# Retention, S5 and memory-attention mixer followed by a PEER expert layer

A Trainium2 kernel in raw Bass, and a series of changes to it. Each change is traced through the code, then its result is given.

The program runs in stages; the changes' stage, `build_hidden`, computes the hidden values of 128 expert chunks and the routing weights of 1024 tokens. Per chunk, the sync engine loads `u_in`, GpSimd splits it into BF16 `u_hi` and `u_lo`, TensorE multiplies them with `xh` and `xl` into `hid_ps`, and ScalarE applies the GELU and stores `g_out`, all with two buffers. During the first 64 chunks, VectorE makes one selection pass per token block: it finds the top 16 pairs per head, ScalarE applies the exponential, TensorE transposes `crow` and `wrow` into `w_ps[0]`, and ScalarE copies the result to `codeT` and `wT`. During the last 64 chunks, VectorE builds one-hot tiles in `hot`, TensorE multiplies them into the four `w_ps` banks, and ScalarE gathers them in `wbuf` for storing. Counting semaphores order everything, several with a starting increment that stands for buffers free at the beginning.

## The inputs

The reference program's inputs, by name, type and shape:

~~~text
x: float32 [1, 1024, 1024]
mem: float32 [1, 256, 1024]
positions: int32 [1, 1024]
norm_mix: float32 [1, 1024]
w_in: float32 [1, 1024, 5632]
norm_mem: float32 [1, 1024]
w_mem_kv: float32 [1, 1024, 512]
s5_a_re: float32 [1, 16, 64]
s5_a_im: float32 [1, 16, 64]
s5_log_dt: float32 [1, 16]
s5_b_re: float32 [1, 16, 64, 16]
s5_b_im: float32 [1, 16, 64, 16]
s5_c_re: float32 [1, 16, 16, 64]
s5_c_im: float32 [1, 16, 16, 64]
s5_d: float32 [1, 256]
s5_w_glu: float32 [1, 256, 512]
w_branch_ret: float32 [1, 512, 1024]
w_branch_s5: float32 [1, 256, 1024]
w_branch_mem: float32 [1, 256, 1024]
w_out: float32 [1, 1024, 1024]
norm_ffn: float32 [1, 1024]
peer_w_q: float32 [1, 1024, 2048]
peer_keys: float32 [1, 8, 2, 128, 128]
peer_u: float32 [1, 16384, 1024]
peer_v: float32 [1, 16384, 1024]
norm_final: float32 [1024]
~~~

## The kernel

This version passes the check below. Parts that the changes do not touch are left out, as marked.

~~~python
import math
from contextlib import ExitStack
import numpy as np
import concourse.bass as bass
from concourse import mybir
F32 = mybir.dt.float32
BF16 = mybir.dt.bfloat16
I32 = mybir.dt.int32
U32 = mybir.dt.uint32
ALU = mybir.AluOpType
ACT = mybir.ActivationFunctionType
AX = mybir.AxisListType
P = 128
SEQ, D = 1024, 1024
TB = SEQ // P
KD = D // P
MEM = 256
EPS = 1e-6
HALF = 512
RH, RD = 4, 128
S5T = 8
MH, MD = 4, 64
Q0, K0, V0, G0, U0, GATE0 = 0, 512, 1024, 1536, 2048, 2560
MAGIC = 12582912.0
TWO_PI_HI, TWO_PI_MID, TWO_PI_LO = 6.28125, 0.0019350051879882812, 3.0199159819e-07
PI_BELOW = 3.1415925
GAMMA = [1.0 - 2.0 ** (-5.0 - h) for h in range(RH)]
def constants():
# ... lines 29 to 36 left out
    rows = [np.eye(P), decay.reshape(P, RH * P), kfac, qfac, np.tile(inv, (P, 1)),
            np.tile(np.arange(P, dtype=np.float64), (P, 1)),
            np.tile(np.arange(50, dtype=np.float64), (P, 1))]
    return np.ascontiguousarray(np.concatenate(rows, 1).astype(np.float32))
C_ID, C_DEC, C_KF, C_QF, C_INV, C_IOTA, C_IOTA50 = 0, 128, 640, 644, 648, 712, 840
C_COLS = 890
# ... lines 43 to 92 left out
MAIN = ("z", "qk", "vg", "gate")
OWN_BANK = ("bu", "y")
def build_mixer(nc, ins, h_sb, mem_map):
# ... lines 96 to 105 left out
    def sb(region, name, shape, dt=F32):
        size = int(np.prod(shape[1:])) * (2 if dt == BF16 else 4)
        off = at[region]
        at[region] = off + (size + 31) // 32 * 32
        assert at[region] <= mem_map[region] + mem_map[region + "_size"], (region, name, at[region] - mem_map[region])
        return nc.alloc_sbuf_tensor_at(name, shape, dt, offset=off)
    def sem(name):
        return ctx.enter_context(nc.semaphore(name))
    con = sb("const", "con", [P, C_COLS])
    small = sb("const", "small", [P, 40, 8])
    gains = sb("const", "gains", [P, 2, KD])
    stat = sb("const", "stat", [P, 64])
    nT = sb("nt", "nT", [P, KD, SEQ])
    wring = [sb("w", f"w{i}", [P, KD, HALF]) for i in range(3)]
    zT = sb("zt", "zT", [P, 4, SEQ])
    memT = sb("ret", "memT", [P, KD, MEM])
    mem_x = sb("ret", "mem_x", [P, 2, D])
    at["ret"] = mem_map["ret"]
    retT = sb("ret", "retT", [P, RH, SEQ])
    bbT = sb("s5c", "bbT", [P, 2, S5T, P])
    cT = sb("s5c", "cT", [P, 2, S5T, P])
# ... lines 127 to 130 left out
    at["wbr"] = mem_map["wbr"]
    tab = sb("wbr", "tab", [P, 2, SEQ])
    prod = sb("wbr", "prod", [P, 4, HALF])
    ysc = sb("wbr", "ysc", [P, 2, 2, HALF])
# ... lines 135 to 155 left out
    at["tmp"] = mem_map["tmp"]
    merT_lo = sb("tmp", "merT_lo", [P, 4, SEQ])
    gp = sb("tmp", "gp", [P, 2, HALF])
    xr = sb("tmp", "xr", [P, 2, HALF])
    at["zt"] = mem_map["zt"]
    merT_hi = sb("zt", "merT_hi", [P, 4, SEQ])
    sg = sb("sg", "sg", [P, 2, HALF])
    rt = sb("sg", "rt", [P, 4, 256])
    main_ps = [ctx.enter_context(nc.psum_tensor(f"main{i}", [P, HALF], F32)) for i in range(2)]
    misc_ps = [ctx.enter_context(nc.psum_tensor(f"misc{i}", [P, HALF], F32)) for i in range(2)]
    bu_ps = [ctx.enter_context(nc.psum_tensor(f"bu{i}", [P, HALF], F32)) for i in range(2)]
    p_ps = bu_ps
    y_ps = [ctx.enter_context(nc.psum_tensor(f"y{i}", [P, HALF], F32)) for i in range(2)]
    x_in = [sem(f"x_in{i}") for i in range(TB)]
    con_in = sem("con_in")
    par_in = sem("par_in")
    b_in = sem("b_in")
    c_in = sem("c_in")
# ... lines 174 to 216 left out
    for n, (k, _, _) in enumerate(loads):
        per[n % 3] += 2 if k in ("qk", "vg") else 1
        WCOUNT.append(per[n % 3])
    def done_by_pe(eng, step):
        if step[0] in MAIN:
            eng.wait_ge(main_full, main_no[step] + 1)
        else:
            eng.wait_ge(misc_full, misc_no[step] + 1)
    SC = {"ct": 0, "ln": 1}
    block = ctx.enter_context(nc.Block())
# ... lines 227 to 274 left out
    def _(pool):
        for k, name in ((S_ARE, "s5_a_re"), (S_AIM, "s5_a_im"), (S_LDT, "s5_log_dt"), (S_D, "s5_d")):
            n = ins[name].shape[1]
            pool.dma_start(small[:, k, 0:n], ins[name]).then_inc(par_in, 16)
        pool.dma_start(small[:, S_POSI, :].bitcast(I32), ins["positions"]).then_inc(par_in, 16)
        for k, name in enumerate(("norm_mix", "norm_mem")):
            pool.dma_start(gains[:, k, :], ins[name]).then_inc(par_in, 16)
        pool.dma_start(mem_x[:, :, :], ins["mem"].rearrange("(b p) n -> p b n", p=P)).then_inc(mem_in, 16)
        for k, name in enumerate(("s5_b_re", "s5_b_im")):
# ... lines 284 to 288 left out
        def link(i):
            nonlocal chain
            i.then_inc(pchain, 1)
            chain += 1
            pool.wait_ge(pchain, chain)
# ... lines 294 to 299 left out
        def rotate(hp, tb):
# ... lines 301 to 306 left out
            dst = qkr[:, :].rearrange("p (h c d) -> p h c d", h=4, c=2)
            cos = rope[:, 0, tb, :].unsqueeze(1).to_broadcast([P, 4, 64])
            sin = rope[:, 1, tb, :].unsqueeze(1).to_broadcast([P, 4, 64])
            t = [rt[:, i, :].rearrange("p (h d) -> p h d", h=4) for i in range(4)]
            pool.tensor_tensor(t[0], src[:, :, 0, :], cos, ALU.mult)
# ... lines 312 to 317 left out
            if n >= 2:
                done_by_pe(pool, ("mix", *divmod(n - 2, TB)))
            kf = con[:, C_KF + 2 * hp:C_KF + 2 * hp + 2].unsqueeze(2).to_broadcast([P, 2, P])
            pool.tensor_tensor(kdec[:, n % 2, :].rearrange("p (h d) -> p h d", h=2),
                               qkr[:, 256:512].rearrange("p (h d) -> p h d", h=2), kf,
# ... lines 323 to 331 left out
        def normed(hp, tb):
# ... lines 333 to 338 left out
            link(pool.tensor_tensor(g.rearrange("p (h d) -> p h d", h=2), g.rearrange("p (h d) -> p h d", h=2),
                                    s3.unsqueeze(2).to_broadcast([P, 2, P]), ALU.mult))
            pool.tensor_tensor(ret[:, :], ret[:, :], g, ALU.mult).then_inc(ret_done, 1)
        for s in steps:
# ... lines 343 to 354 left out
    def _(act):
        chain = 0
        def link(i):
            nonlocal chain
            i.then_inc(achain, 1)
            chain += 1
            act.wait_ge(achain, chain)
# ... lines 362 to 371 left out
        for m in range(2):
            act.wait_ge(sq_done, TB + m - 1)
            squares(TB + m, mem_x[:, m, :])
        act.wait_ge(par_in, 16 * 7)
        sm = lambda k: small[:, k, :]
        act.activation(sm(S_DT), sm(S_LDT), ACT.Exp).then_inc(lam_ready, 1)
# ... lines 378 to 634 left out
    def _(dve):
        chain = 0
        def link(i):
            nonlocal chain
            i.then_inc(dchain, 1)
            chain += 1
            dve.wait_ge(dchain, chain)
# ... lines 642 to 655 left out
        for m in range(2):
            dve.wait_ge(rs_done, TB + m + 1)
            ts(mem_x[:, m, :], mem_x[:, m, :], stat[:, 24 + m:25 + m], None, ALU.mult).then_inc(n_ready, 1)
        dve.wait_ge(par_in, 16 * 7)
        dve.wait_ge(con_in, 16)
        for s in [s for s in steps if s[0] in ("xturn", "mturn")]:
# ... lines 662 to 664 left out
            dst = (nT if s[0] == "xturn" else memT)[:, 4 * kh:4 * kh + 4, b * P:(b + 1) * P]
            g = gains[:, 0 if s[0] == "xturn" else 1, 4 * kh:4 * kh + 4].unsqueeze(2).to_broadcast([P, 4, P])
            tt(dst, misc_ps[n % 2][:, :].rearrange("p (k t) -> p k t", k=4), g, ALU.mult).then_inc(misc_out, 1)
        dve.wait_ge(lam_ready, 1)
# ... lines 669 to 673 left out
        tmp = prod[:, 1, :].rearrange("p (b f) -> p b f", b=TB)
        inv = con[:, C_INV:C_INV + 64].unsqueeze(1).to_broadcast([P, TB, 64])
        pos = sm(S_POS).unsqueeze(2).to_broadcast([P, TB, 64])
        link(tt(ang, pos, inv, ALU.mult))
        reduced(rope[:, 1, :, :], rope[:, 0, :, :], ang, tmp).then_inc(rope_ready, 1)
# ... lines 679 to 694 left out
        dve.wait_ge(b_in, 32)
        cr = sm(S_CR).unsqueeze(2).to_broadcast([P, S5T, P])
        ci = sm(S_CI).unsqueeze(2).to_broadcast([P, S5T, P])
        big = wbig[:, :, :]
        tt(bbuf[:, 0, :, :], bsrc[:, 0, :, :], cr, ALU.mult)
# ... lines 700 to 706 left out
        def tables(st):
# ... lines 708 to 715 left out
            n = 1
            while n < SEQ:
                tmp_c, tmp_s = prod[:, 0, 0:n], prod[:, 1, 0:n]
                ts(tmp_c, sn_t[:, 0:n], sn, None, ALU.mult)
                link(ts(tmp_s, c[:, 0:n], sn, None, ALU.mult))
                stt(c[:, n:2 * n], c[:, 0:n], cn, tmp_c, ALU.mult, ALU.subtract)
                link(stt(sn_t[:, n:2 * n], sn_t[:, 0:n], cn, tmp_s, ALU.mult, ALU.add))
                if 2 * n < SEQ:
                    tt(t2[:, 0:1], sn, sn, ALU.mult)
                    link(tt(t2[:, 1:2], cn, sn, ALU.mult))
# ... lines 726 to 732 left out
        for s in steps:
# ... lines 734 to 765 left out
            elif k == "mix":
# ... lines 767 to 771 left out
                ps = misc_ps[misc_no[s] % 2]
                qf = con[:, C_QF + 2 * hp:C_QF + 2 * hp + 2].unsqueeze(2).to_broadcast([P, 2, P])
                tt(ret[:, :].rearrange("p (h d) -> p h d", h=2), ps[:, 0:256].rearrange("p (h d) -> p h d", h=2), qf,
                   ALU.mult)
# ... lines 776 to 792 left out
            elif k == "ascore":
# ... lines 794 to 798 left out
                tt(psc[:, :].rearrange("p (h m) -> p h m", h=2), ps,
                   stat[:, 52:54].unsqueeze(2).to_broadcast([P, 2, MEM]), ALU.subtract).then_inc(misc_out, 1)
            elif k == "aturn":
                _, tb, mp = s
# ... lines 803 to 806 left out
            elif k == "amix":
                n = misc_no[s]
                dve.wait_ge(misc_full, n + 1)
                tt(mo[:, :].rearrange("p (h d) -> p h d", h=2), misc_ps[n % 2][:, 0:P].rearrange("p (h d) -> p h d", h=2),
                   stat[:, 56:58].unsqueeze(2).to_broadcast([P, 2, MD]), ALU.mult).then_inc(misc_out, 1)
            elif k == "aflip":
                _, tb, mp = s
                copy_out(s, zT[:, 2 + mp, tb * P:(tb + 1) * P], P)
            elif k == "bu":
# ... lines 816 to 828 left out
                if st:
                    dve.wait_ge(y_full, 2 * (st - 1) + hf + 1)
                mag = small[:, S_MAG, st:st + 1].to_broadcast([P, HALF])
                for c2 in range(2):
                    init = 0.0 if hf == 0 else small[:, S_CN + c2, 1:2]
# ... lines 834 to 895 left out
PH, PK, NK = 8, 16, 128
HC = 2 * PH
PAIRS = [(0, 1, 16), (1, 1, 8), (2, 1, 5), (3, 1, 4), (4, 1, 3), (5, 3, 2), (8, 8, 1)]
NCAND = sum(na * nb for _, na, nb in PAIRS)
NEG = -3.0e38
CH = NK
GT = 16
WT = 64
CG = 4
def build_scores(nc, ins, h_sb, xh, xl, s_sb, mem_map):
# ... lines 906 to 913 left out
    def sem(name):
        return ctx.enter_context(nc.semaphore(name))
    ident = sb("const", "ident2", [P, P])
    gain = sb("const", "gain2", [P, KD])
    stat = sb("const", "stat2", [P, 64])
    xnT = sb("xnt", "xnT", [P, KD, SEQ])
    wq = [sb("wq", f"wq{i}", [P, KD, 256]) for i in range(2)]
    keys = sb("keys", "keys", [P, HC, NK])
    qT = sb("qt", "qT", [P, 2, SEQ])
    xn = nc.alloc_sbuf_tensor_at("xn", [P, 2, D], F32, offset=mem_map["s"])
    junk = nc.alloc_sbuf_tensor_at("junk2", [P, 2, D], F32, offset=mem_map["s"] + 8192)
    main_ps = [ctx.enter_context(nc.psum_tensor(f"q_ps{i}", [P, HALF], F32)) for i in range(2)]
    misc_ps = [ctx.enter_context(nc.psum_tensor(f"t_ps{i}", [P, HALF], F32)) for i in range(2)]
    par_in, keys_in = sem("par2_in"), sem("keys_in")
    wq_in = [sem(f"wq_in{i}") for i in range(2)]
    sq_done, rs_done, xn_ready = sem("sq2_done"), sem("rs2_done"), sem("xn_ready")
# ... lines 930 to 937 left out
    def _(sp):
        sp.dma_start(ident[:, :], ins["consts"][:, 0:P]).then_inc(par_in, 16)
        sp.dma_start(gain[:, :], ins["norm_ffn"]).then_inc(par_in, 16)
        w = ins["peer_w_q"].rearrange("(k p) n -> p k n", p=P)
        for n in range(HC // 2):
            if n >= 2:
                sp.wait_ge(q_full, 4 * (n - 1))
            sp.dma_start(wq[n % 2][:, :, :], w[:, :, n * 256:(n + 1) * 256]).then_inc(wq_in[n % 2], 16)
            if n == 0:
                sp.dma_start(keys[:, :, :], ins["peer_keys"]).then_inc(keys_in, 16)
    @block.gpsimd
    def _(pool):
        pool.memset(stat[:, 32:33], -0.5).then_inc(half_set, 1)
        pool.wait_ge(half_set, 1)
        for tb in range(TB):
            pool.wait_ge(sq_done, tb + 1)
            pool.tensor_scalar(stat[:, tb:tb + 1], stat[:, tb:tb + 1], 1.0 / D, EPS, ALU.mult, ALU.add).then_inc(pstep, 1)
            pool.wait_ge(pstep, tb + 1)
            pool.tensor_tensor(stat[:, 16 + tb:17 + tb], stat[:, tb:tb + 1], stat[:, 32:33], ALU.pow).then_inc(rs_done, 1)
        for n, (tb, kh) in enumerate(turns):
            pool.wait_ge(hi_done, n + 1)
            part = (slice(None), slice(4 * kh, 4 * kh + 4), slice(tb * P, (tb + 1) * P))
            pool.tensor_tensor(xl[part], xnT[part], xh[part], ALU.subtract).then_inc(lo_done, 1)
    @block.scalar
    def _(act):
        for tb in range(TB):
            if tb >= 2:
                act.wait_ge(sq_done, tb - 1)
            act.activation(junk[:, tb % 2, :], h_sb[:, tb, :], ACT.Square, accum_out=stat[:, tb:tb + 1]).then_inc(sq_done, 1)
        for n, (tb, kh) in enumerate(turns):
            act.wait_ge(turned_out, n + 1)
            part = (slice(None), slice(4 * kh, 4 * kh + 4), slice(tb * P, (tb + 1) * P))
            act.activation(xh[part], xnT[part], ACT.Copy).then_inc(hi_done, 1)
        for hc in range(HC):
            for hf in range(2):
                n = 2 * hc + hf
                act.wait_ge(q_full, n + 1)
                if hc >= 2:
                    act.wait_ge(s_full, 2 * (hc - 1))
                act.activation(qT[:, hc % 2, hf * HALF:(hf + 1) * HALF], main_ps[n % 2][:, :], ACT.Copy).then_inc(q_out, 1)
    @block.tensor
    def _(pe):
        pe.wait_ge(par_in, 32)
        for n, (tb, kh) in enumerate(turns):
            pe.wait_ge(xn_ready, tb + 1)
            if n >= 2:
                pe.wait_ge(turned_out, n - 1)
            for i in range(4):
                mm = pe.transpose(misc_ps[n % 2][:, i * P:(i + 1) * P],
                                  xn[:, tb % 2, (4 * kh + i) * P:(4 * kh + i + 1) * P], ident[:, :])
            mm.then_inc(turned, 1)
        def scores(hc):
            pe.wait_ge(keys_in, 16)
            for g in range(2):
                n = 2 * hc + g
                if n >= 2:
                    pe.wait_ge(s_out, n - 1)
                else:
                    pe.wait_ge(turned_out, 2 * TB)
                pe.wait_ge(q_out, 2 * hc + g + 1)
                for i in range(4):
                    tb = 4 * g + i
                    mm = pe.matmul(misc_ps[n % 2][:, i * P:(i + 1) * P], qT[:, hc % 2, tb * P:(tb + 1) * P],
                                   keys[:, hc, :], start=True, stop=True)
                mm.then_inc(s_full, 1)
        for hc in range(HC):
            for hf in range(2):
                n = 2 * hc + hf
                pe.wait_ge(wq_in[hc // 2 % 2], 16 * (hc // 4 + 1))
                pe.wait_ge(turned_out, 8 * hf + 8)
                if n >= 2:
                    pe.wait_ge(q_out, n - 1)
                for kd in range(KD):
                    mm = pe.matmul(main_ps[n % 2][:, :], wq[hc // 2 % 2][:, kd, (hc % 2) * P:(hc % 2 + 1) * P],
                                   xnT[:, kd, hf * HALF:(hf + 1) * HALF], start=kd == 0, stop=kd == KD - 1)
                mm.then_inc(q_full, 1)
            if hc:
                scores(hc - 1)
        scores(HC - 1)
    @block.vector
    def _(dve):
        dve.wait_ge(par_in, 32)
        def norm(tb):
            dve.wait_ge(rs_done, tb + 1)
            if tb >= 2:
                dve.wait_ge(turned, 2 * (tb - 1))
            dve.tensor_scalar(xn[:, tb % 2, :], h_sb[:, tb, :], stat[:, 16 + tb:17 + tb], None, ALU.mult).then_inc(xn_ready, 1)
        norm(0)
        for n, (tb, kh) in enumerate(turns):
            if kh == 0 and tb + 1 < TB:
                norm(tb + 1)
            dve.wait_ge(turned, n + 1)
            dve.tensor_tensor(xnT[:, 4 * kh:4 * kh + 4, tb * P:(tb + 1) * P],
                              misc_ps[n % 2][:, :].rearrange("p (k t) -> p k t", k=4),
                              gain[:, 4 * kh:4 * kh + 4].unsqueeze(2).to_broadcast([P, 4, P]),
                              ALU.mult).then_inc(turned_out, 1)
        for hc in range(HC):
            for g in range(2):
                n = 2 * hc + g
                dve.wait_ge(s_full, n + 1)
                dve.tensor_copy(s_sb[:, 4 * g:4 * g + 4, hc, :],
                                misc_ps[n % 2][:, :].rearrange("p (b n) -> p b n", b=4)).then_inc(s_out, 1)
    ctx.close()
def build_hidden(nc, ins, xh, xl, s_sb, g_dram, w_dram, mem_map):
    ctx = ExitStack()
    at = dict(mem_map)
    def sb(region, name, shape, dt=F32):
        size = int(np.prod(shape[1:])) * (2 if dt == BF16 else 4)
        off = at[region]
        at[region] = off + (size + 31) // 32 * 32
        assert at[region] <= mem_map[region] + mem_map[region + "_size"], (region, name)
        return nc.alloc_sbuf_tensor_at(name, shape, dt, offset=off)
    def sem(name):
        return ctx.enter_context(nc.semaphore(name))
    con = sb("const", "con3", [P, C_COLS - C_IOTA])
    ident = sb("const", "ident3", [P, P])
    iota = sb("const", "iota_bf", [P, P], BF16)
    iota50 = con[:, C_IOTA50 - C_IOTA:C_IOTA50 - C_IOTA + NCAND]
    u_in = [sb("u", f"u_in{i}", [P, KD, P]) for i in range(2)]
    u_hi = [sb("u", f"u_hi{i}", [P, KD, P], BF16) for i in range(2)]
    u_lo = [sb("u", f"u_lo{i}", [P, KD, P], BF16) for i in range(2)]
    g_out = [sb("g", f"g_out{i}", [P, SEQ]) for i in range(2)]
    codeT = sb("sel", "codeT", [P, SEQ])
    rowT = sb("sel", "rowT", [P, SEQ])
    wT = sb("sel", "wT", [P, SEQ])
    whT = sb("sel", "whT", [P, SEQ])
    sc = sb("hot", "sc", [P, HC, NK])
    top = sb("hot", "top", [P, HC, PK])
    topi = sb("hot", "topi", [P, HC, PK], U32)
    topf = sb("hot", "topf", [P, HC, PK])
    cand = sb("hot", "cand", [P, PH, NCAND])
    code = sb("hot", "code", [P, PH, NCAND])
    fin = sb("hot", "fin", [P, PH, PK])
    posi = sb("hot", "posi", [P, PH, PK], U32)
    posf = sb("hot", "posf", [P, PH, PK])
    wrow = sb("hot", "wrow", [P, PH, PK])
    crow = sb("hot", "crow", [P, PH, PK])
    wsum = sb("hot", "wsum", [P, 2, PH])
    match = sb("hot", "match", [P, 2, PK, NCAND])
    at["hot"] = mem_map["hot"]
    hot = [[sb("hot", f"hot_{n}{i}", [P, GT, P], BF16) for n in ("ihi", "ilo", "j")] for i in range(2)]
    wbuf = [nc.alloc_sbuf_tensor_at(f"wbuf{i}", [P, NK, WT], F32, offset=mem_map["s"] + i * NK * WT * 4) for i in range(2)]
    hid_ps = [ctx.enter_context(nc.psum_tensor(f"hid_ps{i}", [P, 2, HALF], F32)) for i in range(2)]
    w_ps = [ctx.enter_context(nc.psum_tensor(f"w_ps{i}", [P, HALF], F32)) for i in range(4)]
    one = sb("const", "one", [P, KD])
    par_in, iota_ready, one_ready = sem("par3_in"), sem("iota_ready"), sem("one_ready")
    u_loaded = [sem(f"u_loaded{i}") for i in range(2)]
    u_cast, u_ready = sem("u_cast"), sem("u_ready")
    hid_full, hid_out = sem("hid_full"), sem("hid_out")
    g_stored = [sem(f"g_stored{i}") for i in range(2)]
    w_stored = [sem(f"w_stored{i}") for i in range(2)]
    fin_ready, exp_ready = sem("fin_ready"), sem("fin_exp")
    sel_ready, sel_turned, sel_out = sem("sel_ready"), sem("sel_turned"), sem("sel_out")
    hot_ready, w_full, w_out = sem("hot_ready"), sem("w_full"), sem("w_out")
    step = sem("dve_step3")
    SEL = CH // 2 // TB
    block = ctx.enter_context(nc.Block())
    @block.sync
    def _(sp):
        sp.dma_start(con[:, :], ins["consts"][:, C_IOTA:C_COLS]).then_inc(par_in, 16)
        sp.dma_start(ident[:, :], ins["consts"][:, 0:P]).then_inc(par_in, 16)
        with sp.Fori(0, CH // 2) as i:
            for u in range(2):
                sp.wait_ge(u_ready, 2 * i + u + 1)
                sp.dma_start(u_in[u][:, :, :], ins["peer_u"][2 * i + u]).then_inc(u_loaded[u], 16)
    @block.gpsimd
    def _(pool):
        pool.sem_inc(u_ready, 2)
        pool.memset(one[:, :], 1.0).then_inc(one_ready, 1)
        pool.wait_ge(one_ready, 1)
        with pool.Fori(0, CH // 2) as i:
            for u in range(2):
                pool.wait_ge(u_loaded[u], 16 * i + 16)
                pool.wait_ge(hid_full, 2 * i + u + 1)
                pool.tensor_tensor(u_hi[u][:, :, :], u_in[u][:, :, :],
                                   one[:, :].unsqueeze(2).to_broadcast([P, KD, P]), ALU.mult).then_inc(u_cast, 1)
                pool.wait_ge(u_cast, 2 * i + u + 1)
                pool.tensor_tensor(u_lo[u][:, :, :], u_in[u][:, :, :], u_hi[u][:, :, :],
                                   ALU.subtract).then_inc(u_ready, 1)
    @block.scalar
    def _(act):
        act.sem_inc(hid_out, 2)
        act.sem_inc(w_out, 4)
        act.sem_inc(sel_out, 1)
        for i in range(2):
            act.sem_inc(g_stored[i], 16)
            act.sem_inc(w_stored[i], 16)
        def gelu(c, pair, u):
            act.wait_ge(hid_full, c + 3)
            act.wait_ge(g_stored[u], 16 * pair + 16)
            act.activation(g_out[u][:, :], hid_ps[u][:, :, :].rearrange("p a b -> p (a b)"),
                           ACT.Gelu_apprx_tanh).then_inc(hid_out, 1)
            act.wait_ge(hid_out, c + 3)
            act.dma_start(g_dram[c], g_out[u][:, :]).then_inc(g_stored[u], 16)
        with act.Fori(0, TB) as tb:
            for v in range(SEL):
                gelu(tb * SEL + v, tb * (SEL // 2) + v // 2, v % 2)
                if v == SEL - 2:
                    act.wait_ge(fin_ready, tb + 1)
                    act.activation(wrow[:, :, :], wrow[:, :, :], ACT.Exp).then_inc(exp_ready, 1)
            act.wait_ge(sel_turned, tb + 2)
            act.activation(codeT[:, bass.ts(tb, P)], w_ps[0][:, 0:P], ACT.Copy)
            act.activation(wT[:, bass.ts(tb, P)], w_ps[0][:, P:2 * P], ACT.Copy).then_inc(sel_out, 1)
        with act.Fori(0, CH // 2 // 8) as it:
            for v in range(8):
                gelu(CH // 2 + 8 * it + v, CH // 4 + 4 * it + v // 2, v % 2)
                b = v // 4
                if v % 4 == 0:
                    act.wait_ge(w_stored[b], 16 * it + 16)
                for k in range(4):
                    act.wait_ge(w_full, 8 + 4 * (8 * it + v) + k + 1)
                    t0 = GT * (v % 4) + 4 * k
                    act.activation(wbuf[b][:, :, t0:t0 + 4],
                                   w_ps[k][:, :].rearrange("p (t j) -> p j t", t=4), ACT.Copy).then_inc(w_out, 1)
                if v % 4 == 3:
                    act.wait_ge(w_out, 4 + 4 * (8 * it + v) + 4)
                    act.dma_start(w_dram[2 * it + b], wbuf[b][:, :, :]).then_inc(w_stored[b], 16)
        for i in range(2):
            act.wait_ge(g_stored[i], 16 + 16 * (CH // 2))
            act.wait_ge(w_stored[i], 16 + 16 * (SEQ // WT // 2))
    @block.tensor
    def _(pe):
        pe.sem_inc(hid_full, 2)
        pe.sem_inc(w_full, 8)
        pe.sem_inc(sel_turned, 1)
        pe.wait_ge(par_in, 32)
        def hidden(c, u):
            pe.wait_ge(u_ready, c + 3)
            pe.wait_ge(hid_out, c + 1)
            for hf in range(2):
                cols = slice(hf * HALF, (hf + 1) * HALF)
                for kd in range(KD):
                    pe.matmul(hid_ps[u][:, hf, :], u_hi[u][:, kd, :], xh[:, kd, cols], start=kd == 0, stop=False)
                    pe.matmul(hid_ps[u][:, hf, :], u_hi[u][:, kd, :], xl[:, kd, cols], start=False, stop=False)
                    mm = pe.matmul(hid_ps[u][:, hf, :], u_lo[u][:, kd, :], xh[:, kd, cols], start=False,
                                   stop=kd == KD - 1)
            mm.then_inc(hid_full, 1)
        with pe.Fori(0, TB) as tb:
            for v in range(SEL):
                hidden(tb * SEL + v, v % 2)
            pe.wait_ge(sel_ready, tb + 1)
            pe.wait_ge(sel_out, tb + 1)
            pe.transpose(w_ps[0][:, 0:P], crow[:, :, :].rearrange("p h k -> p (h k)"), ident[:, :])
            pe.transpose(w_ps[0][:, P:2 * P], wrow[:, :, :].rearrange("p h k -> p (h k)"),
                         ident[:, :]).then_inc(sel_turned, 1)
        pe.wait_ge(sel_out, TB + 1)
        with pe.Fori(0, CH // 2 // 8) as it:
            for v in range(8):
                hidden(CH // 2 + 8 * it + v, v % 2)
                g = 8 * it + v
                hi, lo, hj = hot[v % 2]
                pe.wait_ge(hot_ready, g + 1)
                for k in range(4):
                    pe.wait_ge(w_out, 4 * g + k + 1)
                    for i in range(4):
                        t = 4 * k + i
                        dst = w_ps[k][:, i * P:(i + 1) * P]
                        pe.matmul(dst, hi[:, t, :], hj[:, t, :], start=True, stop=False)
                        mm = pe.matmul(dst, lo[:, t, :], hj[:, t, :], start=False, stop=True)
                    mm.then_inc(w_full, 1)
    @block.vector
    def _(dve):
        tt, ts = dve.tensor_tensor, dve.tensor_scalar
        dve.wait_ge(par_in, 32)
        dve.tensor_copy(iota[:, :], con[:, 0:P]).then_inc(iota_ready, 1)
        with dve.Fori(0, TB) as tb:
            n = 0
            def link(i):
                nonlocal n
                i.then_inc(step, 1)
                n += 1
                dve.wait_ge(step, n)
            def top16(src, vals, idx, rows):
                for r in rows:
                    i = dve.max(vals[:, r, 0:8], src[:, r, :])
                link(i)
                for r in rows:
                    i = dve.max_index(idx[:, r, 0:8], vals[:, r, 0:8], src[:, r, :])
                link(i)
                for r in rows:
                    i = dve.match_replace(src[:, r, :], vals[:, r, 0:8], src[:, r, :], NEG)
                link(i)
                for r in rows:
                    i = dve.max(vals[:, r, 8:16], src[:, r, :])
                link(i)
                for r in rows:
                    i = dve.max_index(idx[:, r, 8:16], vals[:, r, 8:16], src[:, r, :])
                link(i)
            link(dve.tensor_copy(sc[:, :, :], s_sb[:, bass.ds(tb, 1), :, :].rearrange("p o h n -> p (o h) n")))
            top16(sc, top, topi, range(HC))
            link(dve.tensor_copy(topf[:, :, :], topi[:, :, :]))
            v4 = top[:, :, :].rearrange("p (h c) k -> p h c k", c=2)
            i4 = topf[:, :, :].rearrange("p (h c) k -> p h c k", c=2)
            link(ts(i4[:, :, 0, :], i4[:, :, 0, :], float(NK), None, ALU.mult))
            dve.wait_ge(sel_turned, tb + 1)
            off = 0
            for a, na, nb in PAIRS:
                for dst, src in ((cand, v4), (code, i4)):
                    out = dst[:, :, off:off + na * nb].rearrange("p h (a b) -> p h a b", a=na)
                    x = src[:, :, 0, a:a + na].unsqueeze(3).to_broadcast([P, PH, na, nb])
                    y = src[:, :, 1, 0:nb].unsqueeze(2).to_broadcast([P, PH, na, nb])
                    i = tt(out, x, y, ALU.add)
                off += na * nb
            link(i)
            top16(cand, fin, posi, range(PH))
            tt(wrow[:, :, :], fin[:, :, :], fin[:, :, 0:1].to_broadcast([P, PH, PK]), ALU.subtract).then_inc(fin_ready, 1)
            link(dve.tensor_copy(posf[:, :, :], posi[:, :, :]))
            for h in range(0, PH, 2):
                link(tt(match[:, :, :, :], posf[:, h:h + 2, :].unsqueeze(3).to_broadcast([P, 2, PK, NCAND]),
                        iota50.unsqueeze(1).unsqueeze(1).to_broadcast([P, 2, PK, NCAND]), ALU.is_equal))
                link(tt(match[:, :, :, :], match[:, :, :, :],
                        code[:, h:h + 2, :].unsqueeze(2).to_broadcast([P, 2, PK, NCAND]), ALU.mult))
                link(dve.tensor_reduce(crow[:, h:h + 2, :], match[:, :, :, :], AX.X, ALU.add))
            dve.wait_ge(exp_ready, tb + 1)
            link(dve.tensor_reduce(wsum[:, 0, :], wrow[:, :, :], AX.X, ALU.add))
            link(dve.reciprocal(wsum[:, 1, :], wsum[:, 0, :]))
            dve.sem_clear(step)
            tt(wrow[:, :, :], wrow[:, :, :], wsum[:, 1, :].unsqueeze(2).to_broadcast([P, PH, PK]),
               ALU.mult).then_inc(sel_ready, 1)
        dve.wait_ge(sel_out, TB + 1)
        base = [0]
        def link(i):
            i.then_inc(step, 1)
            base[0] += 1
            dve.wait_ge(step, base[0])
        link(ts(rowT[:, :], codeT[:, :], 1.0 / NK, -(NK - 1) / (2.0 * NK), ALU.mult, ALU.add))
        link(ts(rowT[:, :], rowT[:, :], MAGIC, None, ALU.add))
        link(ts(rowT[:, :], rowT[:, :], -MAGIC, None, ALU.add))
        link(dve.scalar_tensor_tensor(codeT[:, :], rowT[:, :], -float(NK), codeT[:, :], ALU.mult, ALU.add))
        half = hot[0][0][:, 0:8, :].rearrange("p a b -> p (a b)")
        link(dve.tensor_copy(half, wT[:, :]))
        link(dve.tensor_copy(whT[:, :], half))
        link(tt(wT[:, :], wT[:, :], whT[:, :], ALU.subtract))
        with dve.Fori(0, CH // 2 // 2) as q:
            for b in range(2):
                hi, lo, hj = hot[b]
                dve.wait_ge(w_full, 4 * (2 * q + b) + 4)
                for i in range(GT):
                    t = (2 * q + b) * GT + i
                    at_t = lambda x: x[:, bass.ds(t, 1)]
                    ts(hi[:, i, :], iota[:, :], at_t(rowT), at_t(whT), ALU.is_equal, ALU.mult)
                    ts(lo[:, i, :], iota[:, :], at_t(rowT), at_t(wT), ALU.is_equal, ALU.mult)
                    last = ts(hj[:, i, :], iota[:, :], at_t(codeT), None, ALU.is_equal)
                last.then_inc(hot_ready, 1)
    ctx.close()
def build_output(nc, ins, h_sb, g_dram, w_dram, out, mem_map):
    ctx = ExitStack()
    at = dict(mem_map)
    def sb(region, name, shape, dt=F32):
        size = int(np.prod(shape[1:])) * (2 if dt == BF16 else 4)
        off = at[region]
        at[region] = off + (size + 31) // 32 * 32
        assert at[region] <= mem_map[region] + mem_map[region + "_size"], (region, name)
        return nc.alloc_sbuf_tensor_at(name, shape, dt, offset=off)
    def sem(name):
        return ctx.enter_context(nc.semaphore(name))
    stat = sb("const", "stat4", [P, 64])
    gain = sb("const", "gain4", [P, D])
    NW = SEQ // WT
    w_sb = [sb("b", f"w_sb{i}", [P, NW, CG, WT]) for i in range(2)]
    g_sb = [sb("b", f"g_sb{i}", [P, CG, SEQ]) for i in range(2)]
    v_sb = [sb("b", f"v_sb{i}", [P, CG, D]) for i in range(2)]
    a_hi, a_lo, v_hi, v_lo = ([sb("b", f"{n}{i}", [P, CG, SEQ], BF16) for i in range(2)]
                              for n in ("a_hi", "a_lo", "v_hi", "v_lo"))
    ps = [ctx.enter_context(nc.psum_tensor(f"o_ps{i}", [P, HALF], F32)) for i in range(8)]
    gain_in = sem("gain4_in")
    loaded = [sem(f"gwv_loaded{i}") for i in range(2)]
    act_made = sem("act_made")
    ahi_made, alo_made = sem("ahi_made"), sem("alo_made")
    vhi_made, vlo_made = sem("vhi_made"), sem("vlo_made")
    o_full, o_out = sem("o_full"), sem("o_out")
    sq_done, rs_done, y_ready = sem("sq4_done"), sem("rs4_done"), sem("y_ready")
    half_set, pstep, dstep = sem("half_set4"), sem("pool_step4"), sem("dve_step4")
    stored = sem("y_stored")
    NG = CH // CG
    TILES = 2 * TB
    block = ctx.enter_context(nc.Block())
    @block.sync
    def _(sp):
        sp.dma_start(gain[:, :], ins["norm_final"].partition_broadcast(P)).then_inc(gain_in, 16)
        with sp.Fori(0, NG // 2) as i:
            for b in range(2):
                q = 2 * i + b
                sp.wait_ge(alo_made, CG * q + CG)
                sp.wait_ge(vlo_made, CG * q + CG)
                sp.dma_start(v_sb[b][:, :, :], ins["peer_v"][bass.ds(CG * q, CG)].rearrange("c p n -> p c n")).then_inc(loaded[b], 16)
                sp.dma_start(g_sb[b][:, :, :], g_dram[bass.ds(CG * q, CG)].rearrange("c p n -> p c n")).then_inc(loaded[b], 16)
                sp.dma_start(w_sb[b][:, :, :, :].rearrange("p g c t -> p g (c t)"),
                             w_dram[:, :, bass.ds(CG * q, CG), :].rearrange("g p c t -> p g (c t)")).then_inc(loaded[b], 16)
        for tb in range(TB):
            sp.wait_ge(y_ready, tb + 1)
            sp.dma_start(out[tb * P:(tb + 1) * P, :], h_sb[:, tb, :]).then_inc(stored, 16)
        sp.wait_ge(stored, 16 * TB)
    @block.gpsimd
    def _(pool):
        pool.sem_inc(vlo_made, 2 * CG)
        pool.memset(stat[:, 32:33], -0.5).then_inc(half_set, 1)
        pool.wait_ge(half_set, 1)
        with pool.Fori(0, NG // 2) as i:
            for b in range(2):
                q = 2 * i + b
                for c in range(CG):
                    pool.wait_ge(vhi_made, CG * q + c + 1)
                    pool.tensor_tensor(v_lo[b][:, c, :], v_sb[b][:, c, :], v_hi[b][:, c, :],
                                       ALU.subtract).then_inc(vlo_made, 1)
        for tb in range(TB):
            pool.wait_ge(sq_done, tb + 1)
            pool.tensor_scalar(stat[:, tb:tb + 1], stat[:, tb:tb + 1], 1.0 / D, EPS, ALU.mult, ALU.add).then_inc(pstep, 1)
            pool.wait_ge(pstep, tb + 1)
            pool.tensor_tensor(stat[:, 16 + tb:17 + tb], stat[:, tb:tb + 1], stat[:, 32:33], ALU.pow).then_inc(rs_done, 1)
    @block.scalar
    def _(act):
        with act.Fori(0, NG // 2) as i:
            for b in range(2):
                q = 2 * i + b
                act.wait_ge(loaded[b], 48 * i + 48)
                act.wait_ge(o_full, TILES * q + TILES)
                for c in range(CG):
                    act.activation(v_hi[b][:, c, :], v_sb[b][:, c, :], ACT.Copy).then_inc(vhi_made, 1)
                for c in range(CG):
                    act.wait_ge(act_made, CG * q + c + 1)
                    act.activation(a_hi[b][:, c, :], g_sb[b][:, c, :], ACT.Copy).then_inc(ahi_made, 1)
        for tb in range(TB):
            act.wait_ge(o_out, 8 + (NG - 1) * TILES + 2 * tb + 2)
            if tb == 0:
                act.wait_ge(o_full, TILES * NG + 2 * TILES)
            if tb >= 4:
                act.wait_ge(sq_done, tb - 3)
            act.activation(v_sb[0][:, tb % 4, :], h_sb[:, tb, :], ACT.Square, accum_out=stat[:, tb:tb + 1]).then_inc(sq_done, 1)
    @block.tensor
    def _(pe):
        pe.sem_inc(o_full, 2 * TILES)
        with pe.Fori(0, NG // 2) as i:
            for b in range(2):
                q = 2 * i + b
                pe.wait_ge(vlo_made, CG * q + 3 * CG)
                pe.wait_ge(alo_made, CG * q + 3 * CG)
                for n in range(TILES):
                    tb, hf = divmod(n, 2)
                    tok, col = slice(tb * P, (tb + 1) * P), slice(hf * HALF, (hf + 1) * HALF)
                    pe.wait_ge(o_out, TILES * q + n + 1)
                    bank = ps[n % 8][:, :]
                    for c in range(CG):
                        pe.matmul(bank, a_hi[b][:, c, tok], v_hi[b][:, c, col], start=c == 0, stop=False)
                        pe.matmul(bank, a_hi[b][:, c, tok], v_lo[b][:, c, col], start=False, stop=False)
                        mm = pe.matmul(bank, a_lo[b][:, c, tok], v_hi[b][:, c, col], start=False, stop=c == CG - 1)
                    mm.then_inc(o_full, 1)
    @block.vector
    def _(dve):
        dve.sem_inc(o_out, 8)
        dve.sem_inc(alo_made, 2 * CG)
        def activations(q, i, b):
            dve.wait_ge(loaded[b], 48 * i + 48)
            dve.wait_ge(o_full, TILES * q + TILES)
            for c in range(CG):
                g = g_sb[b][:, c, :].rearrange("p (g t) -> p g t", g=NW)
                dve.tensor_tensor(g, g, w_sb[b][:, :, c, :], ALU.mult).then_inc(act_made, 1)
            for c in range(CG):
                dve.wait_ge(ahi_made, CG * q + c + 1)
                dve.tensor_tensor(a_lo[b][:, c, :], g_sb[b][:, c, :], a_hi[b][:, c, :], ALU.subtract).then_inc(alo_made, 1)
        def join(q, tiles):
            for n in tiles:
                tb, hf = divmod(n, 2)
                acc = h_sb[:, tb, hf * HALF:(hf + 1) * HALF]
                dve.wait_ge(o_full, TILES * q + 2 * TILES + n + 1)
                dve.tensor_tensor(acc, acc, ps[n % 8][:, :], ALU.add).then_inc(o_out, 1)
        activations(0, 0, 0)
        with dve.Fori(0, NG // 2 - 1) as i:
            activations(2 * i + 1, i, 1)
            join(2 * i, range(TILES))
            activations(2 * i + 2, i + 1, 0)
            join(2 * i + 1, range(TILES))
        activations(NG - 1, NG // 2 - 1, 1)
        join(NG - 2, range(TILES))
        join(NG - 1, range(TILES))
        dve.wait_ge(gain_in, 16)
        for tb in range(TB):
            dve.wait_ge(rs_done, tb + 1)
            dve.scalar_tensor_tensor(h_sb[:, tb, :], h_sb[:, tb, :], stat[:, 16 + tb:17 + tb], gain[:, :],
                                     ALU.mult, ALU.mult).then_inc(y_ready, 1)
    ctx.close()
BASE = 16512
# ... lines 1420 to 1426 left out
MIX_MAP = regions(("const", 5.75), ("nt", 32), ("w", 48), ("zt", 16), ("ret", 16), ("s5c", 20),
                  ("wbr", 32), ("tmp", 30), ("sg", 8))
SCORE_MAP = regions(("const", 5.75), ("nt", 32), ("xhl", 32), ("s", 64), ("xnt", 32), ("wq", 16),
                    ("keys", 8), ("qt", 8))
HIDDEN_MAP = regions(("const", 5.75), ("nt", 32), ("xhl", 32), ("s", 64), ("u", 16), ("g", 8),
                     ("sel", 16), ("hot", 24))
OUT_MAP = regions(("const", 5.75), ("nt", 32), ("b", 160))
def build_program(nc, ins, out):
    h_sb = nc.alloc_sbuf_tensor_at("h", [P, TB, D], F32, offset=MIX_MAP["nt"])
    xh = nc.alloc_sbuf_tensor_at("xh", [P, KD, SEQ], BF16, offset=SCORE_MAP["xhl"])
    xl = nc.alloc_sbuf_tensor_at("xl", [P, KD, SEQ], BF16, offset=SCORE_MAP["xhl"] + KD * SEQ * 2)
    s_sb = nc.alloc_sbuf_tensor_at("scores", [P, TB, HC, NK], F32, offset=SCORE_MAP["s"])
    g_dram = nc.dram_tensor("g_scratch", [CH, P, SEQ], F32).ap()
    w_dram = nc.dram_tensor("w_scratch", [SEQ // WT, P, NK, WT], F32).ap()
# ... lines 1441 to 1471 left out
def kernel(**inputs):
# ... lines 1473 to 1476 left out
    ins = {n: nc.dram_tensor("in_" + n, v.shape, mybir.dt.from_np(v.dtype), kind="ExternalInput").ap()
           for n, v in arrays.items()}
    out = nc.dram_tensor("out", [SEQ, D], F32, kind="ExternalOutput").ap()
    build_program(nc, ins, out)
    r = run_bass_kernel_spmd(nc, [{"in_" + n: v for n, v in arrays.items()}], core_ids=[0])
    return r.results[0]["out"].reshape(1, SEQ, D)
~~~

## The check

Each version is built for the chip and then run in the instruction-level simulator with its race detector on. The run must end, and the outputs must be finite and agree with the reference within bounds. A version can fail by a data race (a PSUM bank conflict among them), a semaphore race, a deadlock, NaN or inf, wrong values, a read of memory that it has not written, or a refusal by the build. The simulator fills memory that was never written with NaN and refuses most reads of bytes that still belong to an earlier tile.

## Change 1, to the kernel above

~~~diff
--- before.py
+++ after.py
@@ -1254,7 +1254,7 @@
             dve.sem_clear(step)
             tt(wrow[:, :, :], wrow[:, :, :], wsum[:, 1, :].unsqueeze(2).to_broadcast([P, PH, PK]),
                ALU.mult).then_inc(sel_ready, 1)
-        dve.wait_ge(sel_out, TB + 1)
+        dve.wait_ge(sel_out, TB)
         base = [0]
         def link(i):
             i.then_inc(step, 1)
~~~

The change lowers the count of `sel_out` that VectorE waits for between its selection loop and the `rowT` computation from `TB + 1` to `TB`. Two things are to be checked: whether every column of `codeT` and `wT` has been written by ScalarE before VectorE reads them, and whether the last transposes have finished reading `crow` and `wrow` before the `hot` tiles are written over them.

ScalarE starts `sel_out` at 1 with `act.sem_inc(sel_out, 1)` and adds 1 per pass on the `wT` copy. A count of `TB` = 8 is therefore 1 plus the copies of passes 0 to 6. The copies of pass 7 fill columns 896 to 1023 of `codeT` and `wT`. They wait for `sel_turned` at 9, which the transposes of pass 7 supply, and those wait for `sel_ready` at 8 from VectorE's last `wrow` product. VectorE now waits for none of this chain. Its next instruction, `link(ts(rowT[:, :], codeT[:, :], ...`, reads all 1024 columns while the last 128 hold nothing that this stage has written, and the check refuses that read.

In region `hot`, `wrow` and `crow` take bytes 16000 to 17023, and `hot[1]` begins at byte 12288 and covers them. Besides the lowered wait, the wait in front of its first writes asks for `w_full` at 8, which `pe.sem_inc(w_full, 8)` alone supplies, so the last transposes are not ordered before them. That fault stands later in VectorE's stream, so the `codeT` read is met first.

Verdict: it reads memory that it has not written, or goes out of bounds.

Result: the version read memory that it had not written, or went out of bounds.

~~~text
RuntimeError: Attempt to read data for sbuf tensor codeT_6924 (id: 76) accessed memory that's potentially conflicting with
  - xnT_5886 (line 913, 
~~~

## Change 2, to the kernel above

~~~diff
--- before.py
+++ after.py
@@ -1109,8 +1109,8 @@
             for u in range(2):
                 pool.wait_ge(u_loaded[u], 16 * i + 16)
                 pool.wait_ge(hid_full, 2 * i + u + 1)
-                pool.tensor_tensor(u_hi[u][:, :, :], u_in[u][:, :, :],
-                                   one[:, :].unsqueeze(2).to_broadcast([P, KD, P]), ALU.mult).then_inc(u_cast, 1)
+                pool.wait_ge(u_ready, 2)
+                pool.tensor_copy(u_hi[u][:, :, :], u_in[u][:, :, :]).then_inc(u_cast, 1)
                 pool.wait_ge(u_cast, 2 * i + u + 1)
                 pool.tensor_tensor(u_lo[u][:, :, :], u_in[u][:, :, :], u_hi[u][:, :, :],
                                    ALU.subtract).then_inc(u_ready, 1)
@@ -1118,13 +1118,9 @@
     def _(act):
         act.sem_inc(hid_out, 2)
         act.sem_inc(w_out, 4)
-        act.sem_inc(sel_out, 1)
-        for i in range(2):
-            act.sem_inc(g_stored[i], 16)
-            act.sem_inc(w_stored[i], 16)
         def gelu(c, pair, u):
             act.wait_ge(hid_full, c + 3)
-            act.wait_ge(g_stored[u], 16 * pair + 16)
+            act.wait_ge(g_stored[u], 16 * pair)
             act.activation(g_out[u][:, :], hid_ps[u][:, :, :].rearrange("p a b -> p (a b)"),
                            ACT.Gelu_apprx_tanh).then_inc(hid_out, 1)
             act.wait_ge(hid_out, c + 3)
@@ -1135,7 +1131,7 @@
                 if v == SEL - 2:
                     act.wait_ge(fin_ready, tb + 1)
                     act.activation(wrow[:, :, :], wrow[:, :, :], ACT.Exp).then_inc(exp_ready, 1)
-            act.wait_ge(sel_turned, tb + 2)
+            act.wait_ge(sel_turned, tb + 1)
             act.activation(codeT[:, bass.ts(tb, P)], w_ps[0][:, 0:P], ACT.Copy)
             act.activation(wT[:, bass.ts(tb, P)], w_ps[0][:, P:2 * P], ACT.Copy).then_inc(sel_out, 1)
         with act.Fori(0, CH // 2 // 8) as it:
@@ -1143,7 +1139,7 @@
                 gelu(CH // 2 + 8 * it + v, CH // 4 + 4 * it + v // 2, v % 2)
                 b = v // 4
                 if v % 4 == 0:
-                    act.wait_ge(w_stored[b], 16 * it + 16)
+                    act.wait_ge(w_stored[b], 16 * it)
                 for k in range(4):
                     act.wait_ge(w_full, 8 + 4 * (8 * it + v) + k + 1)
                     t0 = GT * (v % 4) + 4 * k
@@ -1153,13 +1149,12 @@
                     act.wait_ge(w_out, 4 + 4 * (8 * it + v) + 4)
                     act.dma_start(w_dram[2 * it + b], wbuf[b][:, :, :]).then_inc(w_stored[b], 16)
         for i in range(2):
-            act.wait_ge(g_stored[i], 16 + 16 * (CH // 2))
-            act.wait_ge(w_stored[i], 16 + 16 * (SEQ // WT // 2))
+            act.wait_ge(g_stored[i], 16 * (CH // 2))
+            act.wait_ge(w_stored[i], 16 * (SEQ // WT // 2))
     @block.tensor
     def _(pe):
         pe.sem_inc(hid_full, 2)
         pe.sem_inc(w_full, 8)
-        pe.sem_inc(sel_turned, 1)
         pe.wait_ge(par_in, 32)
         def hidden(c, u):
             pe.wait_ge(u_ready, c + 3)
@@ -1176,11 +1171,11 @@
             for v in range(SEL):
                 hidden(tb * SEL + v, v % 2)
             pe.wait_ge(sel_ready, tb + 1)
-            pe.wait_ge(sel_out, tb + 1)
+            pe.wait_ge(sel_out, tb)
             pe.transpose(w_ps[0][:, 0:P], crow[:, :, :].rearrange("p h k -> p (h k)"), ident[:, :])
             pe.transpose(w_ps[0][:, P:2 * P], wrow[:, :, :].rearrange("p h k -> p (h k)"),
                          ident[:, :]).then_inc(sel_turned, 1)
-        pe.wait_ge(sel_out, TB + 1)
+        pe.wait_ge(sel_out, TB)
         with pe.Fori(0, CH // 2 // 8) as it:
             for v in range(8):
                 hidden(CH // 2 + 8 * it + v, v % 2)
@@ -1229,7 +1224,7 @@
             v4 = top[:, :, :].rearrange("p (h c) k -> p h c k", c=2)
             i4 = topf[:, :, :].rearrange("p (h c) k -> p h c k", c=2)
             link(ts(i4[:, :, 0, :], i4[:, :, 0, :], float(NK), None, ALU.mult))
-            dve.wait_ge(sel_turned, tb + 1)
+            dve.wait_ge(sel_turned, tb)
             off = 0
             for a, na, nb in PAIRS:
                 for dst, src in ((cand, v4), (code, i4)):
@@ -1254,7 +1249,7 @@
             dve.sem_clear(step)
             tt(wrow[:, :, :], wrow[:, :, :], wsum[:, 1, :].unsqueeze(2).to_broadcast([P, PH, PK]),
                ALU.mult).then_inc(sel_ready, 1)
-        dve.wait_ge(sel_out, TB + 1)
+        dve.wait_ge(sel_out, TB)
         base = [0]
         def link(i):
             i.then_inc(step, 1)
~~~

The change drops the initial increments of `sel_out`, `sel_turned`, `g_stored` and `w_stored`, lowers the waits on them, and makes `u_hi` with `tensor_copy` after a wait on `u_ready`. Two things are to be checked: whether each lowered wait still stands for the same finished work, and whether `u_hi` and `u_lo` still sum to `u_in` as the matmuls need.

Each of the four semaphores loses its starting 1 or 16, and every wait on it drops by the same amount. `act.wait_ge(sel_turned, tb + 1)` still stands for the transposes of passes 0 to `tb`. TensorE's waits for `tb` and `TB` still stand for that many passes of copies, and VectorE's `sel_turned` wait for all earlier transposes. For the stores, `16 * pair` and `16 * it` count 16 for each earlier store from `g_out[u]` and `wbuf[b]`. Each store semaphore has at most one store in flight, so the full multiple of 16 means landed data, as the Trainium skill states under "DMA: Bandwidth & Descriptors". The final counts match 64 and 8 stores per buffer.

`u_hi[u]` is BF16, so `tensor_copy` rounds `u_in` just as a product with 1.0 does. `pool.wait_ge(u_cast, 2 * i + u + 1)` holds the subtraction until that copy is complete, so `u_lo` is the remainder, rounded to BF16 as before. The wait for `u_ready` at 2 is met by `pool.sem_inc(u_ready, 2)` and blocks nothing.

Verdict: it passes the check.

Result: the version passed the check.

## Change 3, on top of change 2

~~~diff
--- before.py
+++ after.py
@@ -1079,8 +1079,7 @@
     wbuf = [nc.alloc_sbuf_tensor_at(f"wbuf{i}", [P, NK, WT], F32, offset=mem_map["s"] + i * NK * WT * 4) for i in range(2)]
     hid_ps = [ctx.enter_context(nc.psum_tensor(f"hid_ps{i}", [P, 2, HALF], F32)) for i in range(2)]
     w_ps = [ctx.enter_context(nc.psum_tensor(f"w_ps{i}", [P, HALF], F32)) for i in range(4)]
-    one = sb("const", "one", [P, KD])
-    par_in, iota_ready, one_ready = sem("par3_in"), sem("iota_ready"), sem("one_ready")
+    par_in, iota_ready = sem("par3_in"), sem("iota_ready")
     u_loaded = [sem(f"u_loaded{i}") for i in range(2)]
     u_cast, u_ready = sem("u_cast"), sem("u_ready")
     hid_full, hid_out = sem("hid_full"), sem("hid_out")
@@ -1103,8 +1102,6 @@
     @block.gpsimd
     def _(pool):
         pool.sem_inc(u_ready, 2)
-        pool.memset(one[:, :], 1.0).then_inc(one_ready, 1)
-        pool.wait_ge(one_ready, 1)
         with pool.Fori(0, CH // 2) as i:
             for u in range(2):
                 pool.wait_ge(u_loaded[u], 16 * i + 16)
@@ -1234,6 +1231,7 @@
                     i = tt(out, x, y, ALU.add)
                 off += na * nb
             link(i)
+            dve.wait_ge(sel_turned, tb)
             top16(cand, fin, posi, range(PH))
             tt(wrow[:, :, :], fin[:, :, :], fin[:, :, 0:1].to_broadcast([P, PH, PK]), ALU.subtract).then_inc(fin_ready, 1)
             link(dve.tensor_copy(posf[:, :, :], posi[:, :, :]))
@@ -1246,9 +1244,10 @@
             dve.wait_ge(exp_ready, tb + 1)
             link(dve.tensor_reduce(wsum[:, 0, :], wrow[:, :, :], AX.X, ALU.add))
             link(dve.reciprocal(wsum[:, 1, :], wsum[:, 0, :]))
-            dve.sem_clear(step)
             tt(wrow[:, :, :], wrow[:, :, :], wsum[:, 1, :].unsqueeze(2).to_broadcast([P, PH, PK]),
                ALU.mult).then_inc(sel_ready, 1)
+            dve.wait_ge(sel_ready, tb + 1)
+            dve.sem_clear(step)
         dve.wait_ge(sel_out, TB)
         base = [0]
         def link(i):
~~~

The change removes `one` and `one_ready`, adds a wait on `sel_turned` before `top16(cand, ...)`, and moves `dve.sem_clear(step)` behind the last `wrow` product and a wait on `sel_ready`. Two things are to be checked: whether no increment of `step` is outstanding when it is cleared, and whether no remaining instruction depends on `one` or `one_ready`.

VectorE's loop body calls `link` 29 times per pass: once for `sc`, ten times in the two `top16` calls, four times for `topf`, the scaling of `i4`, the candidate sums and `posf`, twelve times in the `match` loop, and twice for `wsum`. Each call waits for its own count, so after `dve.reciprocal` all 29 increments of `step` have arrived. The `wrow` product that follows increments only `sel_ready`. The wait for `sel_ready` at `tb + 1` is met by that product itself, which depends on nothing behind the wait. The clear therefore finds nothing outstanding, and both `n = 0` and `base = [0]` restart from a zero semaphore. The second `sel_turned` wait asks for a count already reached earlier in the pass.

In the version it starts from, `u_hi` comes from `tensor_copy`. `one` occurs only in its allocation and the `memset`, and `one_ready` only in its creation, the `memset` and one wait; all go together. `one` was the last `sb` call in `const`, after `con`, `ident` and `iota`, so no other buffer moves.

Verdict: it passes the check.

Result: the version passed the check.

## Change 4, on top of change 2

~~~diff
--- before.py
+++ after.py
@@ -1109,8 +1109,8 @@
             for u in range(2):
                 pool.wait_ge(u_loaded[u], 16 * i + 16)
                 pool.wait_ge(hid_full, 2 * i + u + 1)
-                pool.wait_ge(u_ready, 2)
-                pool.tensor_copy(u_hi[u][:, :, :], u_in[u][:, :, :]).then_inc(u_cast, 1)
+                pool.tensor_tensor(u_hi[u][:, :, :], u_in[u][:, :, :],
+                                   one[:, :].unsqueeze(2).to_broadcast([P, KD, P]), ALU.mult).then_inc(u_cast, 1)
                 pool.wait_ge(u_cast, 2 * i + u + 1)
                 pool.tensor_tensor(u_lo[u][:, :, :], u_in[u][:, :, :], u_hi[u][:, :, :],
                                    ALU.subtract).then_inc(u_ready, 1)
~~~

The change makes `u_hi` on GpSimd with a `tensor_tensor` product of `u_in` and `one` instead of `tensor_copy`, and removes the wait for `u_ready` to reach 2. Two things are to be checked: whether `one` holds 1.0 in all its elements before the first product reads it, and whether the remaining waits keep `u_hi` from being overwritten while TensorE still reads it.

`pool.memset(one[:, :], 1.0).then_inc(one_ready, 1)` writes all 8 elements of `one` on 128 partitions. `pool.wait_ge(one_ready, 1)` stands between it and the `Fori`, and no later line of the stage writes `one`. Every product therefore reads 1.0 through the broadcast to `[P, KD, P]`, and the write to the BF16 tile `u_hi` rounds `u_in` as a copy would. The subtraction for `u_lo` still waits for `u_cast`.

For chunk c = `2 * i + u`, the previous reader of `u_hi[u]` is `hidden` of chunk c - 2. `hid_full` starts at 2 and rises by 1 on the last of the 48 matmuls of each chunk. Waiting for c + 1 means that c - 1 chunks, numbers 0 to c - 2, are done. The Trainium skill, under "TensorE: Matmul & The Clock Gate", says that matmuls complete in program order, so that increment covers all 48. The removed wait asked for 2, which `pool.sem_inc(u_ready, 2)` supplies before the loop and nothing lowers, so it protected nothing.

Verdict: it passes the check.

Result: the version passed the check.

## Change 5, on top of change 4

~~~diff
--- before.py
+++ after.py
@@ -1175,7 +1175,7 @@
             pe.transpose(w_ps[0][:, 0:P], crow[:, :, :].rearrange("p h k -> p (h k)"), ident[:, :])
             pe.transpose(w_ps[0][:, P:2 * P], wrow[:, :, :].rearrange("p h k -> p (h k)"),
                          ident[:, :]).then_inc(sel_turned, 1)
-        pe.wait_ge(sel_out, TB)
+        pe.wait_ge(sel_out, TB + 1)
         with pe.Fori(0, CH // 2 // 8) as it:
             for v in range(8):
                 hidden(CH // 2 + 8 * it + v, v % 2)
~~~

The change raises the count of `sel_out` that TensorE waits for between its two loops from `TB` to `TB + 1`. Two things are to be checked: whether ScalarE's increments bring `sel_out` to the count that TensorE waits for, and whether ScalarE's last copies out of `w_ps[0]` are finished before the matmuls of the second loop write that bank.

In the version it starts from, `sel_out` has no starting increment. Its only source is the `wT` copy inside `with act.Fori(0, TB) as tb:`, which runs 8 times, so the semaphore ends at 8. `pe.wait_ge(sel_out, TB + 1)` asks for 9, and TensorE stops between its loops.

By then 64 chunks have passed, so `hid_full` is 2 + 64 = 66. ScalarE's next `gelu`, for chunk 64, needs 67. GpSimd prepares chunks 64 and 65 and then needs 67 for chunk 66. The sync engine needs `u_ready` at 69 for chunk 68 and has 2 + 66 = 68. VectorE passes its own wait for 8, fills `hot[0]` and `hot[1]`, and then needs `w_full` at 12, where only the starting 8 exist. Every one of these waits depends on matmuls behind TensorE's wait.

The eighth increment is attached to the last copy out of `w_ps[0]`. The matmuls of the second loop that write that bank stand behind the unmet wait and never start, so the bank itself is not endangered.

Verdict: it deadlocks.

Result: the version deadlocked.

~~~text
DeadlockException: Deadlock detected!
simulate(): machine quiescent with 7 timeline(s) still parked — deadlock:
  The program has branches, so an instruction said to be still to come may never run.
  Core 0: PE is stuck at I-7897 (RegisterMove, just after kernel.py:1176): sel_out (Sem187) is 8 and must be >= 9. Everything found on this core that adds to it has run; ACT I-7145 (Activation, kernel.py:1136) is the last in program order.
  Core 0: PL is stuck at I-7000 (TensorTensor, kernel.py:1112): hid_full (Sem177) is 66 and must be >= 67. PE I-7956 (Matmult, kernel.py:1167) would add 1, but comes 51 instructions after I-7897, where PE is stuck; 7 more instructions would add to it.
[cut]
~~~

## Change 6, to the kernel above

~~~diff
--- before.py
+++ after.py
@@ -1159,7 +1159,6 @@
     def _(pe):
         pe.sem_inc(hid_full, 2)
         pe.sem_inc(w_full, 8)
-        pe.sem_inc(sel_turned, 1)
         pe.wait_ge(par_in, 32)
         def hidden(c, u):
             pe.wait_ge(u_ready, c + 3)
~~~

The change removes TensorE's initial increment of `sel_turned` by 1 and leaves all waits on that semaphore as they were. Two things are to be checked: whether VectorE's wait for `tb + 1` can be met in each pass before that pass's own transposes, and whether ScalarE's wait for `tb + 2` can be met by the transposes issued up to that pass.

`sel_turned` now starts at 0 and rises only by the second transpose of each pass. In pass 0, VectorE reaches `dve.wait_ge(sel_turned, tb + 1)` before the candidate sums and needs 1. TensorE's first transposes wait for `sel_ready` at 1, which VectorE adds with the last `wrow` product of pass 0, behind that very wait. Neither can move. ScalarE parks after its seventh `gelu` at `act.wait_ge(fin_ready, tb + 1)`, because the `wrow` subtraction is also behind VectorE's wait. TensorE finishes chunks 0 to 7, leaving `hid_full` at 10. GpSimd then stops at chunk 10, which needs 11, and the sync engine at chunk 12, where `u_ready` is 12 and 13 is needed.

ScalarE's wait for `tb + 2` would need 2 in pass 0, while the transposes of pass 0 supply only 1. Those of pass 1 wait for `sel_out` at 2, which needs the copies behind ScalarE's wait. This is a second circle, but ScalarE is already parked at `fin_ready` earlier in the same pass, so VectorE's is met first.

Verdict: it deadlocks.

Result: the version deadlocked.

~~~text
DeadlockException: Deadlock detected!
simulate(): machine quiescent with 20 timeline(s) still parked — deadlock:
  core 0 I-10588: parked on SemWait { wait: SyncWait { sync_type: semaphore, id: 176, ant_name: Some("u_ready"), wait_mode: sem_ge_reg, wait_value: None, wait_reg: Some("SP_tmp_6962") }, receive_overhead_ns: 0 }
  core 0 I-7000: parked on SemWait { wait: SyncWait { sync_type: semaphore, id: 177, ant_name: Some("hid_full"), wait_mode: sem_ge_reg, wait_value: None, wait_reg: Some("Pool_tmp_6997") }, receive_overhead_ns: 35 }
  core 0 I-7002: parked on DeviceAcquire { device: Engine { engine: Pool, component: WAIT_STAGE }, role: OTHER, parts: DeviceParts { mask: 65535, mode: 0 } }
  core 0 I-7005: parked on DeviceAcquire { device: Engine { engine: Pool, component: WAIT_STAGE }, role: OTHER, parts: DeviceParts { mask: 65535, mode: 0 } }
[cut]
~~~

## Change 7, on top of change 3

~~~diff
--- before.py
+++ after.py
@@ -1231,7 +1231,6 @@
                     i = tt(out, x, y, ALU.add)
                 off += na * nb
             link(i)
-            dve.wait_ge(sel_turned, tb)
             top16(cand, fin, posi, range(PH))
             tt(wrow[:, :, :], fin[:, :, :], fin[:, :, 0:1].to_broadcast([P, PH, PK]), ALU.subtract).then_inc(fin_ready, 1)
             link(dve.tensor_copy(posf[:, :, :], posi[:, :, :]))
@@ -1244,10 +1243,9 @@
             dve.wait_ge(exp_ready, tb + 1)
             link(dve.tensor_reduce(wsum[:, 0, :], wrow[:, :, :], AX.X, ALU.add))
             link(dve.reciprocal(wsum[:, 1, :], wsum[:, 0, :]))
+            dve.sem_clear(step)
             tt(wrow[:, :, :], wrow[:, :, :], wsum[:, 1, :].unsqueeze(2).to_broadcast([P, PH, PK]),
                ALU.mult).then_inc(sel_ready, 1)
-            dve.wait_ge(sel_ready, tb + 1)
-            dve.sem_clear(step)
         dve.wait_ge(sel_out, TB)
         base = [0]
         def link(i):
~~~

The change removes the second wait on `sel_turned` and the wait on `sel_ready` from VectorE's loop, and puts `dve.sem_clear(step)` back before the last `wrow` product. Two things are to be checked: whether the earlier wait on `sel_turned` orders the transposes before VectorE rewrites `wrow` and `crow`, and whether every increment of `step` has been waited for when it is cleared.

In pass `tb`, VectorE waits for `sel_turned` at `tb` just before `off = 0`. The semaphore starts at 0 and gains 1 with the second transpose of each pass, so this count means that the transposes of passes 0 to `tb` - 1 are done. Both rewrites, the `wrow` subtraction after `top16(cand, ...)` and the `tensor_reduce` into `crow`, stand behind that wait. The removed one asked for the same count of a semaphore that nothing lowers. The `wrow` product of the previous pass is also covered, since its transposes waited for `sel_ready` from it.

The body calls `link` 29 times, and each call waits for the count that its own increment produces. The last is `link(dve.reciprocal(wsum[:, 1, :], wsum[:, 0, :]))`, so 29 increments have arrived before `dve.sem_clear(step)`. The product behind the clear increments `sel_ready`, never `step`, so nothing arrives late. The next pass begins with `n = 0`, and after pass 7 `base = [0]` begins at zero too. `dve.wait_ge(sel_out, TB)` then covers the last product through its transposes and copies.

Verdict: it passes the check.

Result: the version passed the check.
